# Vector-engine tail: what gates the gain multiply of the last token tile's down-projection output before the final residual

A Trainium2 kernel in raw Bass, reviewed for correctness before it was run.

## The reference

~~~python
import math
import jax, jax.numpy as jnp
from jax import lax
import numpy as np
D_MODEL = 1024
BATCH = 1
SEQ = 512
DEPTH = 1
CHUNK = 64
HEAD_DIM = 64
Q_BLOCK = 128
A_HEADS = 4
A_QK = A_HEADS * 2 * HEAD_DIM
A_WIDTH = A_HEADS * 2 * HEAD_DIM
B_HEADS = 8
B_KV_HEADS = 2
B_WINDOW_CHUNKS = 2
B_WIDTH = B_HEADS * HEAD_DIM
B_KV = B_KV_HEADS * HEAD_DIM
C_HEADS = 8
C_LEFT_CHUNKS = 8
C_WIDTH = C_HEADS * HEAD_DIM
C_MAX_REL = 256
C_REL_SIZE = C_MAX_REL + CHUNK
T5_BUCKETS = 32
T5_MAX_DIST = 128
D_FF = 2816
CONV_W = 3
N_BRANCHES = 3
EPS = 1e-6
NEG_INF = -1e30
IN_SIZES = [A_QK, A_QK, A_WIDTH, B_WIDTH, B_KV, B_KV, C_WIDTH, C_WIDTH, C_WIDTH]
IN_COLS = sum(IN_SIZES)
SPLIT_POINTS = [int(v) for v in np.cumsum(IN_SIZES)[:-1]]
kernel_name = "hybrid_gated_streaming_encoder"
def rmsnorm(x, g, eps=EPS):
    xf = x.astype(jnp.float32)
    y = xf * lax.rsqrt(jnp.mean(xf * xf, axis=-1, keepdims=True) + eps)
    return (y * g.astype(jnp.float32)).astype(x.dtype)
def t5_bucket(rel):
    nb = T5_BUCKETS // 2
    max_exact = nb // 2
    ret = jnp.where(rel > 0, nb, 0)
    n = jnp.abs(rel)
    nf = jnp.maximum(n, 1).astype(jnp.float32)
    large = max_exact + (jnp.log(nf / max_exact) / math.log(T5_MAX_DIST / max_exact)
                         * (nb - max_exact)).astype(jnp.int32)
    large = jnp.minimum(large, nb - 1)
    return ret + jnp.where(n < max_exact, n, large)
def t5_bias(table, rel):
    return jnp.moveaxis(table[t5_bucket(rel)], -1, 0).astype(jnp.float32)
def diff_attention(q, k, v, t5_tab, lam, lam_init, subln_g):
    seq = q.shape[1]
    scale = HEAD_DIM ** -0.5
    outs = []
    for blk in range(seq // Q_BLOCK):
        q0 = blk * Q_BLOCK
        k_len = q0 + Q_BLOCK
        s = jnp.einsum('bqhmd,bkhmd->bhmqk', q[:, q0:k_len], k[:, :k_len]).astype(jnp.float32) * scale
        q_pos = q0 + jnp.arange(Q_BLOCK)
        k_pos = jnp.arange(k_len)
        bias = t5_bias(t5_tab, k_pos[None, :] - q_pos[:, None])
        allowed = (k_pos[None, :] // CHUNK) <= (q_pos[:, None] // CHUNK)
        s = jnp.where(allowed, s + bias[None, :, None], NEG_INF)
        p = jax.nn.softmax(s, axis=-1)
        w = p[:, :, 0] - lam * p[:, :, 1]
        outs.append(jnp.einsum('bhqk,bkhe->bqhe', w.astype(v.dtype), v[:, :k_len]))
    o = jnp.concatenate(outs, axis=1)
    o = rmsnorm(o, subln_g, eps=1e-5) * (1.0 - lam_init)
    return o.reshape(o.shape[0], seq, A_WIDTH)
def sliding_window_sink_attention(q, k, v, t5_tab, sinks):
    bsz, seq = q.shape[:2]
    nc = seq // CHUNK
    rep = B_HEADS // B_KV_HEADS
    band = B_WINDOW_CHUNKS * CHUNK
    scale = HEAD_DIM ** -0.5
    qc = q.reshape(bsz, nc, CHUNK, B_KV_HEADS, rep, HEAD_DIM)
    idx = jnp.arange(nc)[:, None] + jnp.arange(B_WINDOW_CHUNKS)[None, :]
    def gather_band(t):
        tc = t.reshape(bsz, nc, CHUNK, B_KV_HEADS, HEAD_DIM)
        tp = jnp.pad(tc, ((0, 0), (B_WINDOW_CHUNKS - 1, 0), (0, 0), (0, 0), (0, 0)))
        return tp[:, idx].reshape(bsz, nc, band, B_KV_HEADS, HEAD_DIM)
    kb, vb = gather_band(k), gather_band(v)
    s = jnp.einsum('bcqgrd,bckgd->bcgrqk', qc, kb).astype(jnp.float32) * scale
    rel = jnp.arange(band)[None, :] - (B_WINDOW_CHUNKS - 1) * CHUNK - jnp.arange(CHUNK)[:, None]
    bias = t5_bias(t5_tab, rel).reshape(B_KV_HEADS, rep, CHUNK, band)
    valid = (jnp.arange(nc)[:, None] + jnp.arange(band)[None, :] // CHUNK) >= (B_WINDOW_CHUNKS - 1)
    s = jnp.where(valid[None, :, None, None, None, :], s + bias, NEG_INF)
    sink = jnp.broadcast_to(sinks.astype(jnp.float32).reshape(B_KV_HEADS, rep, 1, 1), s.shape[:-1] + (1,))
    p = jax.nn.softmax(jnp.concatenate([s, sink], axis=-1), axis=-1)[..., :band]
    o = jnp.einsum('bcgrqk,bckgd->bcqgrd', p.astype(v.dtype), vb)
    return o.reshape(bsz, seq, B_WIDTH)
def chunk_band_attention(q, k, v, rel_tab):
    bsz, seq = q.shape[:2]
    nc = seq // CHUNK
    nb = C_LEFT_CHUNKS + 1
    band = nb * CHUNK
    scale = HEAD_DIM ** -0.5
    qc = q.reshape(bsz, nc, CHUNK, C_HEADS, HEAD_DIM)
    idx = jnp.arange(nc)[:, None] + jnp.arange(nb)[None, :]
    def gather_band(t):
        tc = t.reshape(bsz, nc, CHUNK, C_HEADS, HEAD_DIM)
        tp = jnp.pad(tc, ((0, 0), (C_LEFT_CHUNKS, 0), (0, 0), (0, 0), (0, 0)))
        return tp[:, idx].reshape(bsz, nc, band, C_HEADS, HEAD_DIM)
    kb, vb = gather_band(k), gather_band(v)
    s = jnp.einsum('bcqhd,bckhd->bchqk', qc, kb).astype(jnp.float32) * scale
    rel = jnp.arange(band)[None, :] - C_LEFT_CHUNKS * CHUNK - jnp.arange(CHUNK)[:, None]
    rel_idx = jnp.clip(rel, -C_MAX_REL, CHUNK - 1) + C_MAX_REL
    bias = jnp.moveaxis(rel_tab[rel_idx], -1, 0).astype(jnp.float32)
    valid = (jnp.arange(nc)[:, None] + jnp.arange(band)[None, :] // CHUNK) >= C_LEFT_CHUNKS
    s = jnp.where(valid[None, :, None, None, :], s + bias, NEG_INF)
    p = jax.nn.softmax(s, axis=-1)
    o = jnp.einsum('bchqk,bckhd->bcqhd', p.astype(v.dtype), vb)
    return o.reshape(bsz, seq, C_WIDTH)
def conv_ffn(u, w_up, conv_w, conv_b, w_down):
    h = u @ w_up
    h = lax.conv_general_dilated(h, conv_w[:, None, :], window_strides=(1,),
                                 padding=((CONV_W - 1, 0),),
                                 dimension_numbers=('NWC', 'WIO', 'NWC'),
                                 feature_group_count=2 * D_FF) + conv_b
    gate, up = jnp.split(h, 2, axis=-1)
    return (jax.nn.gelu(gate, approximate=True) * up) @ w_down
def setup_inputs(seed: int = 0) -> dict:
    key = jax.random.key(seed)
    ks = jax.random.split(key, 24)
    def nrm(k, shape, scale):
        return jax.random.normal(k, shape, jnp.float32) * scale
    return {
        'x': nrm(ks[0], (BATCH, SEQ, D_MODEL), 1.0),
        'w_in': nrm(ks[1], (DEPTH, D_MODEL, IN_COLS), D_MODEL ** -0.5),
        'lambda_q1': nrm(ks[2], (DEPTH, HEAD_DIM), 0.1),
        'lambda_k1': nrm(ks[3], (DEPTH, HEAD_DIM), 0.1),
        'lambda_q2': nrm(ks[4], (DEPTH, HEAD_DIM), 0.1),
        'lambda_k2': nrm(ks[5], (DEPTH, HEAD_DIM), 0.1),
        'subln_g': 1.0 + nrm(ks[6], (DEPTH, 2 * HEAD_DIM), 0.02),
        't5_table': nrm(ks[7], (T5_BUCKETS, A_HEADS + B_HEADS), 0.5),
        'sinks': nrm(ks[8], (DEPTH, B_HEADS), 0.5),
        'c_rel_table': nrm(ks[9], (DEPTH, C_REL_SIZE, C_HEADS), 0.5),
        'w_proj_a': nrm(ks[10], (DEPTH, A_WIDTH, D_MODEL), A_WIDTH ** -0.5),
        'w_proj_b': nrm(ks[11], (DEPTH, B_WIDTH, D_MODEL), B_WIDTH ** -0.5),
        'w_proj_c': nrm(ks[12], (DEPTH, C_WIDTH, D_MODEL), C_WIDTH ** -0.5),
        'w_gate': nrm(ks[13], (DEPTH, D_MODEL, N_BRANCHES * D_MODEL), D_MODEL ** -0.5),
        'b_gate': nrm(ks[14], (DEPTH, N_BRANCHES * D_MODEL), 0.1),
        'w_out': nrm(ks[15], (DEPTH, D_MODEL, D_MODEL), D_MODEL ** -0.5),
        'g_pre_mix': 1.0 + nrm(ks[16], (DEPTH, D_MODEL), 0.02),
        'g_post_mix': 1.0 + nrm(ks[17], (DEPTH, D_MODEL), 0.02),
        'g_pre_ffn': 1.0 + nrm(ks[18], (DEPTH, D_MODEL), 0.02),
        'g_post_ffn': 1.0 + nrm(ks[19], (DEPTH, D_MODEL), 0.02),
        'w_ffn_up': nrm(ks[20], (DEPTH, D_MODEL, 2 * D_FF), D_MODEL ** -0.5),
        'conv_w': nrm(ks[21], (DEPTH, CONV_W, 2 * D_FF), CONV_W ** -0.5),
        'conv_b': nrm(ks[22], (DEPTH, 2 * D_FF), 0.02),
        'w_ffn_down': nrm(ks[23], (DEPTH, D_FF, D_MODEL), D_FF ** -0.5),
    }
def reference(x, w_in, lambda_q1, lambda_k1, lambda_q2, lambda_k2, subln_g, t5_table, sinks,
              c_rel_table, w_proj_a, w_proj_b, w_proj_c, w_gate, b_gate, w_out,
              g_pre_mix, g_post_mix, g_pre_ffn, g_post_ffn, w_ffn_up, conv_w, conv_b, w_ffn_down):
    bsz, seq, _ = x.shape
    h = x
    for i in range(DEPTH):
        u = rmsnorm(h, g_pre_mix[i])
        proj = u @ w_in[i]
        qa, ka, va, qb, kb, vb, qc, kc, vc = jnp.split(proj, SPLIT_POINTS, axis=-1)
        lam_init = 0.8 - 0.6 * math.exp(-0.3 * i)
        lam = (jnp.exp(jnp.sum(lambda_q1[i].astype(jnp.float32) * lambda_k1[i].astype(jnp.float32)))
               - jnp.exp(jnp.sum(lambda_q2[i].astype(jnp.float32) * lambda_k2[i].astype(jnp.float32)))
               + lam_init)
        ya = diff_attention(qa.reshape(bsz, seq, A_HEADS, 2, HEAD_DIM),
                            ka.reshape(bsz, seq, A_HEADS, 2, HEAD_DIM),
                            va.reshape(bsz, seq, A_HEADS, 2 * HEAD_DIM),
                            t5_table[:, :A_HEADS], lam, lam_init, subln_g[i])
        yb = sliding_window_sink_attention(qb.reshape(bsz, seq, B_HEADS, HEAD_DIM),
                                           kb.reshape(bsz, seq, B_KV_HEADS, HEAD_DIM),
                                           vb.reshape(bsz, seq, B_KV_HEADS, HEAD_DIM),
                                           t5_table[:, A_HEADS:], sinks[i])
        yc = chunk_band_attention(qc.reshape(bsz, seq, C_HEADS, HEAD_DIM),
                                  kc.reshape(bsz, seq, C_HEADS, HEAD_DIM),
                                  vc.reshape(bsz, seq, C_HEADS, HEAD_DIM),
                                  c_rel_table[i])
        gates = jax.nn.sigmoid(u @ w_gate[i] + b_gate[i]).reshape(bsz, seq, N_BRANCHES, D_MODEL)
        mixed = (gates[:, :, 0] * (ya @ w_proj_a[i])
                 + gates[:, :, 1] * (yb @ w_proj_b[i])
                 + gates[:, :, 2] * (yc @ w_proj_c[i]))
        h = h + rmsnorm(mixed @ w_out[i], g_post_mix[i])
        u = rmsnorm(h, g_pre_ffn[i])
        h = h + rmsnorm(conv_ffn(u, w_ffn_up[i], conv_w[i], conv_b[i], w_ffn_down[i]), g_post_ffn[i])
    return h
_drawn_inputs = setup_inputs
def setup_inputs(seed=0):
    import zlib
    import numpy as np
    out = dict(_drawn_inputs(seed))
    spreads = {}
    factors = {'subln_g': 3.289,
     'sinks': 64.0,
     'g_post_mix': 3.477,
     'g_pre_ffn': 3.493,
     'g_post_ffn': 17.39,
     'conv_b': 3.564}
    for name, (base, spread) in spreads.items():
        noise = np.random.default_rng([zlib.crc32(name.encode()), seed]).standard_normal(out[name].shape)
        drawn = base * np.exp(spread * noise) if base else spread * noise
        out[name] = __import__('jax').numpy.asarray(drawn.astype(out[name].dtype))
    for name, factor in factors.items():
        out[name] = (out[name] * factor).astype(out[name].dtype)
    return out
~~~

## The kernel before

This version passed the check below.

Parts that the change does not touch are left out, as marked.

~~~python
import concourse.bass as bass
from concourse import mybir
from contextlib import ExitStack
ALU = mybir.AluOpType
ACT = mybir.ActivationFunctionType
F32 = mybir.dt.float32
F32R = mybir.dt.float32r
P = 128
SEQ, D = 512, 1024
CHUNK = 64
KT = D // P
TT = SEQ // P
FF = 2816
FT = FF // P
A_HEADS, PAIR_HEADS = 4, 8
UNITS = 12
SLOTS = UNITS * TT
RING = 4
SLOT_CUTS = {"A": (0, 5, 11, 17, 24), "C": (0, 5, 10, 16, 24), "B": (0, 6, 11, 17, 24)}
WARM_UP = (5, 4, 20)
LO_PIECES = 4
EPS, SUB_EPS = 1e-6, 1e-5
LAM_INIT = 0.2
NEG = -1e30
LOWEST = -3.0e38
BIAS_LEN = SEQ - 1 + CHUNK
REL0 = SEQ - 1
DIAG = SEQ - P
QA, KA, VA, QB, KB, VB, QC, KC, VC = 0, 512, 1024, 1536, 2048, 2176, 2304, 2816, 3328
Y_HI, Y_LO = 0, UNITS
QK_PG, V_PG, PT_PG, K_LAST_PG = 24, 34, 38, 42
Q_LO_PG = Y_HI + 10
MIX_HI, MIX_LO = 24, 32
ACT_HI, ACT_LO = 0, FT
EARLY_PG = 6
N_PAGES = 2 * FT
SC_BANK, PT_BANK, O_BANK, G_BANK = 0, 2, 4, 6
P_PAGE, YTOK_PAGE, BIAS_PAGE = 0, 2, 4
SINK_OUT = 256
T_ATT = 3 * 9 + 3 * 3 + 2
T_MIX = 4 * KT
T_OUT = KT
T_UP = 2 * FT
T_DOWN = FT
B_MIX = T_ATT
B_OUT = B_MIX + T_MIX
B_UP = B_OUT + T_OUT
B_DOWN = B_UP + T_UP
T_ALL = B_DOWN + T_DOWN
# ... lines 50 to 92 left out
TILES, STEPS, FINISH = attention_gemms()
QK_TILES = [t for t, (kind, _) in enumerate(TILES) if kind in "qk"]
# ... lines 95 to 104 left out
def build_encoder(nc, x, w_in, lambda_q1, lambda_k1, lambda_q2, lambda_k2, subln_g, t5_table, sinks,
# ... lines 106 to 116 left out
    bias_dram = nc.dram_tensor("bias_by_distance", [heads_all, BIAS_LEN], F32, kind="Internal")
    with ExitStack() as ctx:
        def sb(name, shape, dtype=F32):
            return ctx.enter_context(nc.sbuf_tensor(name, shape, dtype))
        def sem(name):
            return ctx.enter_context(nc.semaphore(name))
# ... lines 123 to 155 left out
        psum = ctx.enter_context(nc.psum_tensor("banks", [P, 8, 512], F32))
# ... lines 157 to 177 left out
        def junk(n, t):
            i = 2 * (norm_count(n, t) % 3)
            return pages[:, i:i + 2, :].rearrange("p h n -> p (h n)")
        def split_tile(t):
# ... lines 182 to 224 left out
        w_lo_done = sem("w_lo_done")
        tile_used = sem("tile_used")
        ident_zero = sem("ident_zero")
        ones_set = sem("ones_set")
# ... lines 229 to 234 left out
        probs_cleared = sem("probs_cleared")
        squares = sem("squares")
        mean_done = sem("mean_done")
        rstd_done = sem("rstd_done")
# ... lines 239 to 288 left out
        block = ctx.enter_context(nc.Block())
        def norm_count(n, t):
            return (t + 1, 4 + 2 * t + 1, 4 + 2 * t + 2, 12 + t + 1)[n]
        def y_count(u, half):
# ... lines 293 to 412 left out
        def _(pool):
# ... lines 414 to 433 left out
            def rstd(n, t):
                c = norm_count(n, t)
                pool.wait_ge(squares, c)
                pool.tensor_scalar(norm_ms[:, n, t:t + 1], norm_ss[:, n, t:t + 1], 1.0 / D, EPS,
                                   ALU.mult, ALU.add).then_inc(mean_done, 1)
# ... lines 439 to 491 left out
            for t in range(TT):
# ... lines 493 to 498 left out
                if t < TT - 1:
                    w_lo_early(B_UP + 1 + t, slice(LO_PIECES // 2, LO_PIECES))
            rest = T_ALL - B_UP - RING
            with pool.Fori(0, rest // 4, 1) as i:
                for j in range(4):
                    w_lo(i * 4 + (B_UP + RING + j), (B_UP + RING + j) % RING)
            for t in range(T_ALL - rest % 4, T_ALL):
                w_lo(t, t % RING)
            for t in range(TT - 1):
                rstd(3, t)
            t, c = TT - 1, norm_count(3, TT - 1)
            ms = norm_ms[:, 3, t:t + 1]
            pool.wait_ge(squares, c)
            pool.tensor_scalar(ms, norm_ss[:, 3, t:t + 1], 1.0 / D, EPS, ALU.mult, ALU.add).then_inc(mean_done, 1)
            pool.wait_ge(squares, c + 1)
            pool.wait_ge(mean_done, c)
            pool.tensor_scalar(last_ss[:], last_ss[:], 1.0 / D, ms, ALU.mult, ALU.add).then_inc(mean_done, 1)
# ... lines 516 to 519 left out
        def _(act):
# ... lines 521 to 523 left out
            def w_hi_at(t):
                if t >= RING:
                    act.wait_ge(tile_used, t - RING + 1)
                w_hi(t, t % RING, t // RING)
            def square(n, t, src, width=D):
                if norm_count(n, t) > 3:
                    act.wait_ge(squares, norm_count(n, t) - 3)
                act.activation(junk(n, t)[:, 0:width], src, ACT.Square, accum_out=norm_ss[:, n, t:t + 1]).then_inc(squares, 1)
            def u_high(t, done):
                act.wait_ge(xs_turned, done + t + 1)
# ... lines 534 to 551 left out
            def proj_out(g):
                kind, n = TILES[g]
                src = psum[:, proj_bank(g), :]
                act.wait_ge(tile_used, g + 1)
                if kind == "q":
                    if n >= 2:
# ... lines 558 to 657 left out
            def mix_unit(m, i, j):
# ... lines 659 to 663 left out
                for c in range(4):
                    t = first + c if i is None else i * 8 + (first + c)
                    n = (first + c) // RING if i is None else i * 2 + (first + c) // RING
                    if i is None and j == 0 and c == 1:
                        y_high(SLOTS - 1)
                    act.wait_ge(tile_used, t + 1)
                    if c < 2:
                        act.activation(sg[:, 1 + c, :], psum[:, 4 * j + c, :], ACT.Sigmoid,
# ... lines 672 to 697 left out
            def sq_out(t):
                if t < TT - 1:
                    act.wait_ge(wout_done, t + 1)
                else:
                    act.wait_ge(tile_used, B_OUT + KT)
                square(1, t, bank2(t))
            def sq_h(t):
# ... lines 705 to 719 left out
            def ffn_unit(f, i, j):
                first = B_UP + 2 * j
                for c in range(2):
                    t = first + c if i is None else i * 4 + (first + c)
                    n = (first + c) // RING if i is None else i + (first + c) // RING
                    act.wait_ge(tile_used, t + 1)
                    if i is not None and c == 0:
                        act.wait_ge(act_lo, f - 1)
# ... lines 728 to 743 left out
            with act.Fori(0, (T_DOWN - RING - 2) // 4, 1) as i:
                for j in range(4):
                    b = B_DOWN + RING + 2 + j
                    act.wait_ge(tile_used, i * 4 + (b - RING + 1))
                    w_hi(None, b % RING, i + b // RING)
            for t in range(TT - 1):
# ... lines 750 to 752 left out
            square(3, TT - 1, psum[:, 2 * TT - 2, :], 512)
            act.wait_ge(tile_used, T_ALL)
            act.activation(junk(3, TT - 1)[:, 512:1024], psum[:, 2 * TT - 1, :], ACT.Square, accum_out=last_ss[:])\
               .then_inc(squares, 1)
        @block.vector
        def _(dve):
            sub = ALU.subtract
            def xs(n, t, dst, gain=g_pre):
                dve.wait_ge(rstd_done, norm_count(n, t))
                dve.scalar_tensor_tensor(out=dst, in0=x_tok[:, t, :], scalar=norm_rstd[:, n, t:t + 1],
                                         in1=gain, op0=ALU.mult, op1=ALU.mult).then_inc(xs_done, 1)
# ... lines 764 to 870 left out
                    for _, by_v_lo, rest_m, hi, _ in parts:
                        dve.tensor_tensor(rest_m, by_v_lo, hi, sub).then_inc(y_rest, 1)
                    dve.wait_ge(y_rest, 2 * (y_count(u, qt // 2) - y_count(7, 1)))
                    for by_v_hi, _, rest_m, _, lo in parts:
                        last = dve.tensor_tensor(lo, by_v_hi, rest_m, ALU.add)
                last.then_inc(y_lo, 1)
            def y_tok(s):
                u, qt = divmod(s, TT)
                dst = scratch[:, YTOK_PAGE + u % 2, qt * P:(qt + 1) * P]
                by_v_hi, by_v_lo = psum[:, O_BANK + s % 2, 0:P], psum[:, O_BANK + s % 2, P:2 * P]
                dve.wait_ge(pv_done, s + 1)
                if u >= 2:
                    dve.wait_ge(y_turned, u - 1)
                dve.tensor_scalar(dst, by_v_lo, recip[:, s % 3, 0:1], None, ALU.mult).then_inc(y_part, 1)
                dve.wait_ge(y_part, s + 1)
                dve.scalar_tensor_tensor(out=dst, in0=by_v_hi, scalar=recip[:, s % 3, 0:1], in1=dst,
                                         op0=ALU.mult, op1=ALU.add).then_inc(y_out, 1)
                dve.wait_ge(y_out, s + 1)
                dve.tensor_tensor_reduce(v_sq, dst, dst, 1.0, 0.0, ALU.mult, ALU.add,
                                         head_ss[:, u % 2, qt:qt + 1]).then_inc(head_sq, 1)
            v_sq = wide[:, 0, 0:P]
            def softmax_in(s):
                u, qt = divmod(s, TT)
                k0, blocks = keys_of(u, qt)
                n = sum(b[2] for b in blocks)
                j0 = k0 - qt * P + DIAG
                if s >= 1 and s <= 32:
                    dve.wait_ge(probs_turned, s)
                if branch(u) == "B" and qt == 0:
                    dve.tensor_copy(scratch[:, P_PAGE:P_PAGE + 2, 0], neg_sink[:, 2 * (u - 8):2 * (u - 8) + 2])\
                       .then_inc(sink_set, 1)
                c0 = 0 if branch(u) != "B" else 1
                for m in range(2):
                    b = bias_index(u, m)
                    dve.wait_ge(scores, 2 * s + m + 1)
                    if qt == 0:
                        dve.wait_ge(bias_loaded[b % 4], 32 * (b // 4 + 1))
                    if s in (32, 36) and m == 0:
                        dve.wait_ge(mask_b_done, u - 7)
                    ceiling = -LOWEST if branch(u) != "B" else neg_sink[:, 2 * (u - 8) + m:2 * (u - 8) + m + 1]
                    dve.tensor_tensor_reduce(scratch[:, P_PAGE + m, c0:c0 + n], psum[:, SC_BANK + m, 0:n],
                                             scratch[:, BIAS_PAGE + b % 4, j0:j0 + n], -1.0, ceiling,
                                             ALU.add, ALU.min, negmax[:, s % 2, m:m + 1]).then_inc(biased, 1)
            def softmax_out(s):
                u, qt = divmod(s, TT)
                dve.wait_ge(exp_done, 2 * s + 2)
                rs = rowsum[:, s % 2, :]
                dve.reciprocal(recip[:, s % 3, :], rs).then_inc(recip_done, 1)
                dve.wait_ge(recip_done, s + 1)
                if branch(u) == "A":
                    n = P * (qt + 1)
                    dve.tensor_scalar(lam_ratio[:, s % 2:s % 2 + 1], recip[:, s % 3, 1:2], rs[:, 0:1], neg_lam[:],
                                      ALU.mult, ALU.mult).then_inc(ratio_done, 1)
                    dve.wait_ge(ratio_done, s + 1)
                    dve.scalar_tensor_tensor(out=scratch[:, P_PAGE, 0:n], in0=scratch[:, P_PAGE + 1, 0:n],
                                             scalar=lam_ratio[:, s % 2:s % 2 + 1], in1=scratch[:, P_PAGE, 0:n],
                                             op0=ALU.mult, op1=ALU.add).then_inc(probs_ready, 1)
                else:
                    n = sum(b[2] for b in keys_of(u, qt)[1])
                    for m in range(2):
                        c0 = 0 if branch(u) != "B" else SINK_OUT + 1
                        p_m = scratch[:, P_PAGE + m, c0:c0 + n]
                        last = dve.tensor_scalar(p_m, p_m, recip[:, s % 3, m:m + 1], None, ALU.mult)
                    last.then_inc(probs_ready, 1)
            def results(s):
                u, qt = divmod(s, TT)
                if 1 <= s <= 4 * TT:
                    y_tok(s - 1)
                if s > 4 * TT and qt % 2 == 0:
                    y_low(s - 1)
            def normed_heads(s):
                u, qt = divmod(s, TT)
                if qt == 1 and 1 <= u <= 4:
                    yt = scratch[:, YTOK_PAGE + (u - 1) % 2, :].rearrange("p (t n) -> p t n", n=P)
                    dve.wait_ge(head_rstd_done, u)
                    dve.tensor_tensor(yt, yt, head_rstd[:, (u - 1) % 2, :].unsqueeze(2).to_broadcast([P, TT, P]),
                                      ALU.mult).then_inc(head_normed, 1)
            def projections(s):
                for g in range(3, T_ATT):
                    if FINISH[g] == s and not projection_low_at_once(g):
                        proj_low(g)
            def projection_low_at_once(g):
                return TILES[g][0] == "q"
            for s in range(SLOTS):
                u, qt = divmod(s, TT)
                softmax_in(s)
                if s >= 1:
                    probs_low(s - 1)
                    normed_heads(s - 1)
                    projections(s - 1)
                softmax_out(s)
                if s >= 1:
                    results(s - 1)
                if qt == 0 and u <= 8:
                    dve.wait_ge(v_hi, u + 1)
                    dve.tensor_tensor(v_parts(u)[1], turned_v(u), v_parts(u)[0].bitcast(F32), sub).then_inc(v_lo, 1)
                if qt == 2 and 1 <= u <= 4:
                    y_low_a(u - 1)
                for g in range(3, T_ATT):
                    if FINISH[g] == s and projection_low_at_once(g):
                        proj_low(g)
            probs_low(SLOTS - 1)
            y_low(SLOTS - 1)
            def mix_unit(m, i, j):
                first = B_MIX + 4 * j
                sg = scratch[:, 3 * j:3 * j + 3, :]
                bank = 4 * j
                step = m * 5
                def used(c):
                    return first + c + 1 if i is None else i * 8 + (first + c + 1)
                dve.wait_ge(gates_ready, m * 3 + 3)
                dve.wait_ge(tile_used, used(2))
                dve.tensor_tensor(sg[:, 0, :], sg[:, 0, :], psum[:, bank + 2, :], ALU.mult).then_inc(gated, 1)
                dve.tensor_tensor(sg[:, 2, :], sg[:, 2, :], psum[:, bank + 3, :], ALU.mult).then_inc(gated, 1)
                dve.wait_ge(gated, step + 2)
                dve.tensor_tensor(sg[:, 0, :], sg[:, 0, :], sg[:, 2, :], ALU.add).then_inc(gated, 1)
                dve.wait_ge(tile_used, used(3))
                dve.tensor_tensor(sg[:, 1, :], sg[:, 1, :], psum[:, bank, :], ALU.mult).then_inc(gated, 1)
                dve.wait_ge(gated, step + 4)
                dve.tensor_tensor(scratch[:, 6 + j, :], sg[:, 0, :], sg[:, 1, :], ALU.add).then_inc(gated, 1)
                dve.wait_ge(mix_hi, m + 1)
                dve.tensor_tensor(pages[:, m + MIX_LO, :], scratch[:, 6 + j, :], pages[:, m + MIX_HI, :].bitcast(F32),
                                  sub).then_inc(mix_lo, 1)
            for j in range(2):
                mix_unit(j, None, j)
            with dve.Fori(1, KT // 2, 1) as i:
                for j in range(2):
                    mix_unit(i * 2 + j, i, j)
            dve.wait_ge(h_loaded, 16 * TT)
            dve.wait_ge(gains_loaded, 32)
            def scale(n, t, dst):
                dve.wait_ge(squares, norm_count(n, t))
                dve.tensor_tensor(dst, bank2(t), g_post, ALU.mult).then_inc(scaled, 1)
            def residual(n, t, src, count, parts=1):
                dve.wait_ge(scaled, count)
                dve.wait_ge(rstd_done, norm_count(n, t))
                for i in range(parts):
                    c = slice(i * D // parts, (i + 1) * D // parts)
                    dve.scalar_tensor_tensor(out=x_tok[:, t, c], in0=src[:, c], scalar=norm_rstd[:, n, t:t + 1],
                                             in1=x_tok[:, t, c], op0=ALU.mult, op1=ALU.add).then_inc(h_done, 1)
            def xs_ffn(t):
                if 1 <= t < TT - 1:
                    dve.wait_ge(xs_turned, TT + t)
                xs(2, t, xs_ffn_page[t])
            def scale_out(t):
                if t >= 1:
                    dve.wait_ge(h_done, t)
                scale(1, t, tmp)
            scale_out(0)
            residual(1, 0, tmp, 1)
            xs_ffn(0)
            scale_out(1)
            residual(1, 1, tmp, 2)
            u_low(0, TT)
            xs_ffn(1)
            scale_out(2)
            residual(1, 2, tmp, 3)
            u_low(1, TT)
            scale_out(3)
            residual(1, 3, tmp, 4)
            xs_ffn(2)
            xs_ffn(3)
            u_low(2, TT)
            u_low(3, TT)
            def ffn_unit(f, i, j):
                for c in range(2):
                    y = wide[:, 4 + 2 * j + c, :]
                    dve.wait_ge(taps, f * 2 + (c + 1))
                    for back in (1, 2):
                        if back == 2:
                            dve.wait_ge(conv, f * 5 + (2 * c + 1))
                        tap = cols[:, 44 * (2 - back):44 * (3 - back)]
                        fc = f + FT * c
                        tap = tap[:, fc:fc + 1] if i is None else tap[:, bass.ds(fc, 1)]
                        dve.scalar_tensor_tensor(out=y[:, back:SEQ], in0=psum[:, 2 * j + c, 0:SEQ - back], scalar=tap,
                                                 in1=y[:, back:SEQ], op0=ALU.mult, op1=ALU.add).then_inc(conv, 1)
                y, up = wide[:, 4 + 2 * j, :], wide[:, 5 + 2 * j, :]
                dve.wait_ge(gelu_done, f + 1)
                dve.wait_ge(conv, f * 5 + 4)
                dve.tensor_tensor(y, y, up, ALU.mult).then_inc(conv, 1)
                dve.wait_ge(act_hi, f + 1)
                dve.tensor_tensor(pages[:, f + ACT_LO, :], y, pages[:, f + ACT_HI, :].bitcast(F32), sub)\
                   .then_inc(act_lo, 1)
            for j in range(2):
                ffn_unit(j, None, j)
            with dve.Fori(1, FT // 2, 1) as i:
                for j in range(2):
                    ffn_unit(i * 2 + j, i, j)
            dve.wait_ge(gain_ffn_loaded, 16)
            for t in range(TT):
                page = (tmp, xs_tmp)[t % 2]
                if t < TT - 1:
                    scale(3, t, page)
                    residual(3, t, page, TT + t + 1)
                else:
                    for h in range(2):
                        dve.wait_ge(squares, norm_count(3, t) + h)
                        half = slice(512 * h, 512 * (h + 1))
                        dve.tensor_tensor(page[:, half], psum[:, 2 * t + h, :], g_post[:, half], ALU.mult)\
                           .then_inc(scaled, 1)
                    residual(3, t, page, TT + t + 2, 2)
        @block.tensor
        def _(pe):
            def triple(out, lhs_hi, lhs_lo, rhs_hi, rhs_lo, start, stop):
                pe.matmul(out, lhs_hi, rhs_hi, start=start, stop=False)
                pe.matmul(out, lhs_hi, rhs_lo, start=False, stop=False)
                return pe.matmul(out, lhs_lo, rhs_hi, start=False, stop=stop)
            def turn_tables():
                for i in (0, 1, 3, 4, 5):
                    pe.wait_ge(small_loaded[i], 16)
                pe.transpose(psum[0:12, O_BANK, 0:32], t5_in, ident[0:32, 0:32])
                for c in range(4):
                    pe.transpose(psum[:, O_BANK, 32 + 44 * c:76 + 44 * c], conv_in[:, c, :], ident[0:44, 0:44])
                pe.transpose(psum[:, O_BANK, 208:232], bgate_in, ident[0:24, 0:24])
                for a in range(5):
                    last = pe.transpose(psum[0:8, O_BANK + 1, 64 * a:64 * a + 64], crel_in[:, a, :], ident[0:64, 0:64])
                last.then_inc(tables_turned, 1)
            def turn_tokens(t, done, src):
                pe.wait_ge(xs_done, done + t + 1)
                for k in range(KT):
                    last = pe.transpose(turned_tokens(t, done)[:, k, :], src[:, k * P:(k + 1) * P], ident[:])
                last.then_inc(xs_turned, 1)
            pe.wait_ge(ident_done, 1)
            def keep_clock_up(turns):
                for _ in range(turns):
                    pe.transpose(psum[:, 2, 0:P], ident[:], ident[:])
            keep_clock_up(WARM_UP[0])
            pe.wait_ge(ones_set, 1)
            pe.wait_ge(small_loaded[2], 16)
            for h in range(2):
                last = pe.matmul(psum[:, h, :], ones_row, g_row[:, 512 * h:512 * (h + 1)], start=True, stop=True)
            last.then_inc(gain_spread, 1)
            keep_clock_up(WARM_UP[1])
            for t in range(2):
                turn_tokens(t, 0, x_tok[:, t, :])
            keep_clock_up(WARM_UP[2])
            def bank_free(g):
                if g == 2:
                    pe.wait_ge(tables_out, 3)
                else:
                    kind = TILES[g - 2][0]
                    pe.wait_ge(proj_act, g - 1)
                    if kind in "qk":
                        pe.wait_ge(proj_lo, QK_TILES.index(g - 2) + 1)
            def gemm_steps(steps):
                for g, k in steps:
                    r = g % RING
                    if k == 0:
                        pe.wait_ge(w_lo_done, g + 1)
                        bank_free(g)
                    mm = triple(psum[:, proj_bank(g), :], whi_k[:, r, k, :], wlo_k[:, r, k, :],
                                u_hi[:, k, :], u_lo[:, k, :], k == 0, k == KT - 1)
                    if k == KT - 1:
                        mm.then_inc(tile_used, 1)
            def qk(s):
                u, qt = divmod(s, TT)
                k0, blocks = keys_of(u, qt)
                n = sum(b[2] for b in blocks)
                if qt == 0:
                    g = max(g for g in QK_TILES if TILES[g] in (("q", u), ("k", u)))
                    pe.wait_ge(proj_lo, QK_TILES.index(g) + 1)
                if s >= 1:
                    pe.wait_ge(biased, 2 * s)
                for m in range(2):
                    cq, ck = slice(qt * P, (qt + 1) * P), slice(k0, k0 + n)
                    if branch(u) != "B":
                        pairs = [(pages[:, pg, cq], pages[:, k_page(u, m), ck])
                                 for pg in (q_page(u, m), q_lo_page(u, m))]
                    else:
                        pairs = [(pages[:, q_page(u, m), cq], pages[:, k_shared_page((u - 8) // 2, part), ck])
                                 for part in range(2)]
                    pe.matmul(psum[:, SC_BANK + m, 0:n], pairs[0][0], pairs[0][1], start=True, stop=False)
                    pe.matmul(psum[:, SC_BANK + m, 0:n], pairs[1][0], pairs[1][1], start=False, stop=True)\
                      .then_inc(scores, 1)
            def turn_v(u):
                pe.wait_ge(proj_act, [g for g, x in enumerate(TILES) if x == ("v", u)][0] + 1)
                if 1 <= u < 4:
                    pe.wait_ge(v_lo, u)
                    pe.wait_ge(y_lo, u - 1)
                elif u >= 4:
                    pe.wait_ge(probs_lo, 4 * u)
                for t in range(TT):
                    last = pe.transpose(psum[:, turn_bank(u), t * P:(t + 1) * P], v_feat[:, t * P:(t + 1) * P], ident[:])
                last.then_inc(v_turned, 1)
            def turn_y(u, s):
                if u < 3:
                    pe.wait_ge(v_lo, u + 2)
                else:
                    pe.wait_ge(probs_lo, s)
                pe.wait_ge(head_normed, u + 1)
                for t in range(TT):
                    last = pe.transpose(psum[:, turn_bank(u + 1), t * P:(t + 1) * P],
                                        scratch[:, YTOK_PAGE + u % 2, t * P:(t + 1) * P], ident[:])
                last.then_inc(y_turned, 1)
            def pv(s):
                u, qt = divmod(s, TT)
                _, blocks = keys_of(u, qt)
                pe.wait_ge(probs_lo, s + 1)
                if qt == 0 and u <= 8:
                    pe.wait_ge(v_lo, u + 1)
                vh, vl = v_page(u, 0), v_page(u, 1)
                if branch(u) == "A":
                    if s >= 2:
                        pe.wait_ge(y_out, s - 1)
                elif u == 4:
                    pe.wait_ge(y_out, 4 * TT)
                elif qt % 2 == 0:
                    pe.wait_ge(y_lo, y_count(u - 1, qt // 2))
                if s == 4 * 8 + 1:
                    pe.wait_ge(probs_cleared, 1)
                for b, (kt, _, _) in enumerate(blocks):
                    pc = slice(b * P, (b + 1) * P)
                    v_hi_b, v_lo_b = (pages[:, pg, kt * P:(kt + 1) * P] for pg in (vh, vl))
                    if branch(u) == "A":
                        last_b = b == len(blocks) - 1
                        pe.matmul(psum[:, O_BANK + s % 2, 0:2 * P], pages[:, PT_PG, pc],
                                  pages[:, vh:vh + 2, kt * P:(kt + 1) * P], start=b == 0, stop=False)
                        mm = pe.matmul(psum[:, O_BANK + s % 2, 0:P], pages[:, PT_PG + 2, pc], v_hi_b,
                                       start=False, stop=last_b)
                    elif branch(u) == "C":
                        mm = triple(psum[:, O_BANK + qt // 2, 2 * P * (qt % 2):2 * P * (qt % 2 + 1)],
                                    v_hi_b, v_lo_b, pages[:, PT_PG:PT_PG + 2, pc],
                                    pages[:, PT_PG + 2:PT_PG + 4, pc], b == 0, b == len(blocks) - 1)
                    else:
                        c = 2 * P * kt + P * ((u - 8) // 2)
                        v_hi_lo = pages[:, vh:vh + 2, :].rearrange("p a n -> p (a n)")[:, c:c + P]
                        for part in range(2):
                            mm = pe.matmul(psum[:, O_BANK + qt // 2, 2 * P * (qt % 2):2 * P * (qt % 2 + 1)], v_hi_lo,
                                           pages[:, PT_PG + 2 * part:PT_PG + 2 * part + 2, pc],
                                           start=b == 0 and part == 0, stop=b == len(blocks) - 1 and part == 1)
                mm.then_inc(pv_done, 1)
            def turn_probs(s):
                u, qt = divmod(s, TT)
                k0, blocks = keys_of(u, qt)
                maps = 1 if branch(u) == "A" else 2
                pe.wait_ge(probs_ready, s + 1)
                if s >= 1:
                    pe.wait_ge(probs_lo, s)
                if qt == 0 and 4 <= u <= 8:
                    pe.wait_ge(v_lo, u + 1)
                if qt == 0 and u == 4:
                    pe.wait_ge(y_lo, u - 1)
                if qt == 2 and u == 4:
                    pe.wait_ge(y_lo, u)
                for m in range(maps):
                    for b, (kt, p0, nk) in enumerate(blocks):
                        col = kt * P + p0 - k0 + (SINK_OUT + 1 if branch(u) == "B" else 0)
                        last = pe.transpose(psum[0:nk, PT_BANK + m, b * P:(b + 1) * P],
                                            scratch[:, P_PAGE + m, col:col + nk], ident[:])
                last.then_inc(probs_turned, 1)
            for h in range(2):
                pe.wait_ge(u_lo_done, 2 * h + 2)
                half = slice(2 * P * h, 2 * P * (h + 1))
                for g in range(2):
                    pe.wait_ge(w_lo_done, g + 1)
                    for k in range(KT):
                        mm = triple(psum[:, proj_bank(g), half], whi_k[:, g, k, :], wlo_k[:, g, k, :],
                                    u_hi[:, k, half], u_lo[:, k, half], k == 0, k == KT - 1)
                        if (h, g, k) == (0, 1, 1):
                            turn_tables()
                    if h == 1:
                        mm.then_inc(tile_used, 1)
                    elif g == 0:
                        for t in (2, 3):
                            turn_tokens(t, 0, x_tok[:, t, :])
            gemm_steps(STEPS[-1][2 * KT:])
            def gate_product(first, c, bank):
                for k in range(KT):
                    mm = triple(psum[:, bank + c, :], whi_k[:, (first + c) % RING, k, :],
                                wlo_k[:, (first + c) % RING, k, :], u_hi[:, k, :], u_lo[:, k, :],
                                k == 0, k == KT - 1)
                mm.then_inc(tile_used, 1)
            pe.wait_ge(q_lo_cleared, 2)
            qk(0)
            for s in range(SLOTS):
                u, qt = divmod(s, TT)
                gemm_steps(STEPS[s])
                if qt == 0 and u <= 8:
                    turn_v(u)
                if qt == 2 and 1 <= u <= 4:
                    turn_y(u - 1, s)
                if s >= 1:
                    pv(s - 1)
                if s + 1 < SLOTS:
                    qk(s + 1)
                    turn_probs(s)
            pe.wait_ge(biased, 2 * SLOTS)
            pe.wait_ge(w_lo_done, B_MIX + 1)
            gate_product(B_MIX, 0, 0)
            turn_probs(SLOTS - 1)
            pe.wait_ge(w_lo_done, B_MIX + 2)
            gate_product(B_MIX, 1, 0)
            pv(SLOTS - 1)
            def mix_unit(m, i, j):
# ... lines 1265 to 1278 left out
                for c, branches in ((2, (0, 1)), (3, (2,))):
# ... lines 1280 to 1283 left out
                    for h, br in enumerate(branches):
                        if br == 2:
                            pe.wait_ge(gates_ready, m * 3 + 3)
                        for k in range(4):
                            pg = 4 * br + k
                            mm = triple(psum[:, bank + (2 + h if br < 2 else 0), :],
                                        whi_k[:, r, 4 * h + k, :], wlo_k[:, r, 4 * h + k, :],
                                        pages[:, Y_HI + pg, :], pages[:, Y_LO + pg, :], k == 0, k == 3)
                    mm.then_inc(tile_used, 1)
            for j in range(2):
                mix_unit(j, None, j)
# ... lines 1295 to 1303 left out
            for k in range(RING):
                pe.wait_ge(w_lo_done, B_OUT + k + 1)
                for t in range(TT):
# ... lines 1307 to 1311 left out
                    for half in range(2):
                        mm = out_step(k, t, half)
                mm.then_inc(tile_used, 1)
            pe.wait_ge(mix_lo, KT)
            for t in range(TT):
                for k in range(RING, KT):
# ... lines 1318 to 1322 left out
                    if t == TT - 1:
                        mm.then_inc(tile_used, 1)
                    if t >= 2 and k == RING + 1:
                        turn_tokens(t - 2, TT, xs_ffn_page[t - 2])
            def ffn_unit(f, i, j):
# ... lines 1328 to 1330 left out
                for c in range(2):
                    r = (first + c) % RING
                    pe.wait_ge(w_lo_done, first + c + 1 if i is None else i * 4 + (first + c + 1))
                    for k in range(KT):
                        mm = triple(psum[:, 2 * j + c, :], whi_k[:, r, k, :], wlo_k[:, r, k, :],
                                    u_hi[:, k, :], u_lo[:, k, :], k == 0, k == KT - 1)
                    mm.then_inc(tile_used, 1)
            def up_half(c, h):
                pe.wait_ge(w_lo_done, B_UP + c + 1)
# ... lines 1340 to 1344 left out
                if h == 1:
                    mm.then_inc(tile_used, 1)
            pe.wait_ge(u_lo_done, TT + 2)
            for c in range(RING):
# ... lines 1349 to 1363 left out
            for k in range(FT - RING):
                pe.wait_ge(w_lo_done, B_DOWN + k + 1)
                pe.wait_ge(act_lo, k + 1)
                for t in (2, 3, 0, 1):
                    if k == 0 and t == 0:
                        pe.wait_ge(conv, 5 * FT - 1)
                    for half in range(2):
                        mm = down_step(k, t, half)
                mm.then_inc(tile_used, 1)
            pe.wait_ge(act_lo, FT)
            for t in range(TT - 1):
# ... lines 1375 to 1379 left out
            for half in range(2):
                for k in range(FT - RING, FT):
                    mm = down_step(k, TT - 1, half)
                    if half == 1:
                        mm.then_inc(tile_used, 1)
                if half == 0:
                    mm.then_inc(down_done, 1)
_INS = ['x', 'w_in', 'lambda_q1', 'lambda_k1', 'lambda_q2', 'lambda_k2', 'subln_g', 't5_table', 'sinks',
        'c_rel_table', 'w_proj_a', 'w_proj_b', 'w_proj_c', 'w_gate', 'b_gate', 'w_out', 'g_pre_mix',
        'g_post_mix', 'g_pre_ffn', 'g_post_ffn', 'w_ffn_up', 'conv_w', 'conv_b', 'w_ffn_down']
_OUTS = [((1, 512, 1024), 'float32')]
def kernel(**inputs):
# ... lines 1392 to 1397 left out
    for name in _INS:
        a = _np.ascontiguousarray(inputs[name])
        arrays[f"in_{name}_dram"] = a
        args.append(nc.dram_tensor(f"in_{name}_dram", a.shape, _mybir.dt.from_np(a.dtype), kind="ExternalInput").ap())
    for i, (shape, dtype) in enumerate(_OUTS):
        dt = _mybir.dt.from_np(_np.dtype(dtype))
        args.append(nc.dram_tensor(f"out_{i}_dram", shape, dt, kind="ExternalOutput").ap())
# ... lines 1405 to 1409 left out
~~~

## The change

The last token tile is finished in two 512-column halves, so that its normalisation overlaps the final matmuls. The gain multiply of the second half needs only the finished down-projection in PSUM, not the sum of squares that ScalarE takes from it. The change therefore lets VectorE start that multiply as soon as TensorE has completed its last tile, alongside ScalarE's square. The residual still waits for `rstd_done`, so the statistics are in place before they are used.

~~~diff
--- before.py
+++ after.py
@@ -1062,10 +1062,14 @@
                 if t < TT - 1:
                     scale(3, t, page)
                     residual(3, t, page, TT + t + 1)
                 else:
+                    c = norm_count(3, t)
                     for h in range(2):
-                        dve.wait_ge(squares, norm_count(3, t) + h)
+                        if h == 0:
+                            dve.wait_ge(squares, c)
+                        else:
+                            dve.wait_ge(tile_used, T_ALL)
                         half = slice(512 * h, 512 * (h + 1))
                         dve.tensor_tensor(page[:, half], psum[:, 2 * t + h, :], g_post[:, half], ALU.mult)\
                            .then_inc(scaled, 1)
                     residual(3, t, page, TT + t + 2, 2)
~~~

## The check

The check is the build for the chip, then a run in the instruction-level simulator with its race detector on. The run must end, and the outputs must be finite and agree with the reference within bounds. The ways it can end:

A. it passes
B. a data race: two accesses to the same memory (SBUF, PSUM or DRAM) that nothing orders, a PSUM bank conflict among them
C. a semaphore race: a wait that different increments can meet, or an increment or clear that is not ordered with a wait and can change what the wait sees
D. deadlock or hang: instructions wait on each other for ever, whether the build finds the cycle, the simulator stops, or the run times out
E. NaN or inf turns up in an output or on the way
F. wrong values: finite, but they differ from the reference by more than the check allows
G. a read of memory that was never written or still holds another tile's data, or an access out of bounds
H. the build refuses the kernel: no space, an operand or instruction that the hardware rules do not allow, or a check of the builder such as low-precision accumulation
I. the chip stops the program with an error

## The review, before the run

The change touches one wait. For t = 3, h = 1, VectorE used to wait for `squares >= c + 1`. It now waits for `tile_used >= T_ALL`.

**Semaphore counts.**
- `norm_count(3, 3)` is 12 + 3 + 1 = 16, so `c` is 16. ScalarE raises `squares` to 16 after the first half and to 17 after the second.
- The removed wait was for 17. The pool engine still waits for it with `pool.wait_ge(squares, c + 1)`, so the increment stays in use.
- `tile_used` is raised only by TensorE, in program order. The `T_ALL` increment is attached to the last matmul of half 1, at k = FT - 1. ScalarE already waits on the same value, so it is reachable. There is no cycle and no ambiguous increment.
- `scaled` reaches 4 + 3 + 2 = 9, and the residual waits for TT + t + 2 = 9. `h_done` is unchanged.

**Matmul into bank 7, then the VectorE read.** Half 1 writes `psum[:, 7, :]`. The new wait covers its last matmul, so the data is complete. Values, shapes and initialisation are right.

**Norm statistics.** `residual(3, t, page, TT + t + 2, 2)` still waits for `rstd_done` 16. That should follow the pool's combination of both partial sums; the line that raises it is not shown. The removed wait was not what protected the statistic.

**SBUF.** `page` is `xs_tmp`. Its previous reader is the residual of t = 1 on the same engine, as before. ScalarE's square writes `junk(3, 3)` in `pages` 2 and 3, which VectorE does not touch here. The local name `c` is not captured by any inner function.

**Bank 6, half 0.** VectorE still waits for `squares >= 16`, so ScalarE has left bank 6 before the multiply reads it. ScalarE then goes on to bank 7, a different bank. This is safe.

**Bank 7, half 1: the place that deserves the least trust.** ScalarE runs `act.wait_ge(tile_used, T_ALL)` and then a Square over `psum[:, 2 * TT - 1, :]`. That is bank 7, all 128 partitions and all 512 columns. VectorE now runs `dve.wait_ge(tile_used, T_ALL)` and then reads `psum[:, 2 * t + h, :]` with t = 3 and h = 1. That is the same bank 7, the same partitions and the same columns.

Both instructions hang on the same TensorE increment, and nothing orders one after the other. The old wait on `squares` 17 was the only edge between them.

The overlap is likely to be real in time. Half 1 still has 4 steps of three 512-column matmuls after `down_done`, about 2.6 us at 215 ns each if every matmul runs at the full rate. ScalarE's square of bank 6 and VectorE's multiply of bank 6 take roughly 0.6 us each in that window. Both engines should then be idle, waiting for `T_ALL`, and start together on about half a microsecond of streaming from one bank.

Neither access writes PSUM, so an ordinary read/write hazard test would see nothing. PSUM is stricter. The Trainium skill's page "PSUM — Partial Sum Buffer" says that two different engines on one bank and quadrant at once collide even when both only read, and that the reads can return wrong data.

The rest of the kernel respects this rule. `scale` waits for `squares` before it reads `bank2(t)`, although its arithmetic needs no square. That wait is there to keep the two engines out of one bank. The doubt left is whether the simulator's detector reports read against read. If it does not, the values are right and the version passes.

**Build.** The multiply's operands are unchanged, with one PSUM input and fp32 throughout. The wait is an ordinary one.

Chances: A 0.23, B 0.71, C 0.01, D 0.01, E 0.005, F 0.015, G 0.005, H 0.005, I 0.01.

Forecast: B

## The result

The version failed with a data race.

~~~text
PsumBankConflict: PSUM bank conflict (core 0): Activation READ(banks) and the earlier DVE READ(banks) both use PSUM bank 7, partitions 0-31, and nothing orders them: the earlier instruction is DVE instruction #827 and engine Activation is only synchronized with DVE instructions through #819. Two engines may not access one 2048-byte PSUM bank within the same 32-partition quadrant at the same time, reads included and whether or not their bytes overlap (here partitions 0-127 on DVE and 0-127 on Activation): the bank is one single-ported RAM per partition and the hardware does not arbitrate. On trn2 the NEFF runs to completion and NRT reports TRAINIUM_NC_ERROR_TYPE_PSUM_COLLISION (NRT_EXEC_COMPLETED_WITH_ERR, code 1004), a colliding read can return corrupted data and a colliding Activation or DVE write is mostly dropped; measured for every pairing of a PE write, an Activation read or write and a DVE read or write in one block, clean across quadrants and across banks. Order the two with a semaphore wait, or put them on different banks. (neuron-cc's scheduler fences such pairs, in a pass concourse does not run; Tile serializes the accesses to each PSUM bank.)
Prior Instruction I-3517 : DVE TensorTensor wait:S[tile_used]>=144 out=[dt.float32@wide_set+2560:[[4096, 128], [1, 512]]] in=[dt.float32@banks_set+3584:[[4096, 128], [1, 512]], dt.float32@wide_set+512:[[4096, 128], [1, 512]]] op=AluOpType.mult  update:S[scaled]++1
Current Instruction I-2196 : ACT Activation wait:S[tile_used]>=144 out=[dt.float32r@pages_set+1536:[[22528, 128], [1, 512]], dt.float32@last_ss_set:[[1, 128], [1, 1]]] in=[dt.float32@banks_set+3584:[[4096, 128], [1, 512]], 0, 1, 0] func=ActivationFunctionType.Square  update:S[squares]++1
~~~

## Why

The fault is the new branch for the second half of the last token tile, `dve.wait_ge(tile_used, T_ALL)`, which replaces a wait on `squares`.

With t = TT - 1 = 3 and h = 1, the multiply reads `psum[:, 2 * t + h, :]`, which is bank 7. ScalarE's final square reads `psum[:, 2 * TT - 1, :]`, also bank 7. It is preceded by `act.wait_ge(tile_used, T_ALL)`.

`T_ALL` is 38 + 32 + 8 + 44 + 22 = 144. The tool prints `S[tile_used]>=144` on both instructions. Both inputs are `banks_set+3584`, and 3584 = 7 × 512 places them at the start of bank 7. Each covers 128 partitions and 512 columns.

Order of events:

1. TensorE completes the last matmul of half 1 and raises `tile_used` to 144.
2. That one increment satisfies the wait in front of the VectorE multiply and the wait in front of the ScalarE square.
3. No wait makes either instruction follow the other. The simulator met the VectorE read first, then the ScalarE read, and found ScalarE "only synchronized with DVE instructions through #819" while the earlier read is "DVE instruction #827".
4. The checker reports a bank conflict. Neither instruction writes the bank; the rule it applies says "reads included".

Before the change, h = 1 gave `dve.wait_ge(squares, norm_count(3, t) + h)`, that is `squares >= 17`. ScalarE raises `squares` to 17 on completion of that very square of bank 7. The old wait was therefore the edge "ScalarE has left bank 7". It also implied that the matmuls were done, because ScalarE itself waits for `T_ALL` before the square. The multiply needs no value from the square, so the wait looks removable when only data flow is followed.

The later waits do not help. `residual(3, t, page, TT + t + 2, 2)` waits for `scaled` and `rstd_done`, but it comes after the multiply on VectorE. The pool engine's `pool.wait_ge(squares, c + 1)` orders the pool behind the square, not VectorE.

No repaired version is shown, but the version before the change passed the check. The smallest repair is to put its wait back:

`dve.wait_ge(squares, c + h)`

With `c = norm_count(3, t)` this waits for 16 and then 17, exactly as before, so the passing version is its evidence. In this spelling it is not run. It cures the fault: the multiply starts only after the completed square has raised `squares`, so the two reads of bank 7 cannot overlap. Keeping the `T_ALL` wait beside it would be redundant.

The opposite order is to make ScalarE's last square wait for the second half's `scaled` increment. That would also separate the reads, but it delays the last sum of squares. It is not run.

The other edited lines have no part in the fault. `c = norm_count(3, t)` only names a value, and the h = 0 branch keeps its old wait of 16, which holds VectorE off bank 6 until ScalarE has squared it.

The evidence does not settle how long the two reads would overlap on a chip, or whether anything else in the changed version would fail after this report.

## On a chip

Yes, wherever the two reads overlap in time, which a shared trigger makes likely but no chip run here shows. The Trainium skill's page "PSUM — Partial Sum Buffer" records ScalarE-read with VectorE-read on one bank and quadrant raising `PSUM_COLLISION` (status 1004) on 20 of 20 executes, with each engine issuing 16 back-to-back accesses so that the streams overlap, and with colliding readers mostly getting wrong data. Here each engine issues one such read. Here that could spoil `last_ss` or the scaled second half of the last token tile.

## The review in hindsight

The review named the cause and the right letter. The deciding step was to list every reader of bank 7 and ask what orders them: "Both instructions hang on the same TensorE increment, and nothing orders one after the other." It then refused to close the case on the ground that both only read, and applied the PSUM rule for two engines in one bank.

It kept 0.23 for a pass because it could not tell whether the detector reports read against read. The tool message settles that: reads are included.

One weaker point is the timing estimate. It takes each `down_step` to be three 512-column matmuls, although the body of `down_step` is not shown. The forecast did not need the estimate, since the report rests on missing order and not on measured overlap. The statement that the wait in `scale` "is there to keep the two engines out of one bank" is likewise an inference; what the printed code shows, for the squares taken in `sq_out`, is that the wait has that effect.

## What to carry to other kernels

When a change replaces a wait on a consumer's semaphore with a wait on the producer's, list every other engine that the same producer increment releases and the PSUM banks they touch. A wait that carries no needed data may still be the only thing keeping two engines out of one bank. In PSUM, two readers on different engines need ordering, or different banks or quadrants, just as a reader and a writer do.
